# A change to a kernel

A Trainium2 kernel in Tile. Each change is traced through the code before it is run; then its result is given, and at the end why.

## The inputs

From the reference program:

~~~python
D_MODEL = 1024
BATCH = 1
SEQ = 1024
DEPTH = 1
CHUNK = 64
PLE_DIM = 256
HG_HEADS = 4
HG_DK = 128
HG_DV = 128
HG_WIDTH = HG_HEADS * HG_DV
SB_HEADS = 8
SB_DH = 64
SB_WIDTH = SB_HEADS * SB_DH
Q_BLOCK = 128
D_FF = 2816
CONV_W = 3
DN_ALPHA = (2 * DEPTH) ** 0.25
DN_BETA = (8 * DEPTH) ** -0.25
LN_EPS = 1e-5
RMS_EPS = 1e-6
F_FLOOR = 1e-30
SPLITS = (HG_HEADS * HG_DK, HG_HEADS * HG_DK, HG_WIDTH, HG_WIDTH,
          SB_WIDTH, SB_WIDTH, SB_WIDTH, D_MODEL, D_MODEL)
IN_COLS = int(sum(SPLITS))
SPLIT_IDX = tuple(int(v) for v in np.cumsum(SPLITS)[:-1])
kernel_name = "hgrn2_stickbreaking_gated_hybrid_deepnorm"
_drawn_inputs = setup_inputs
def setup_inputs(seed: int = 0) -> dict:
    key = jax.random.key(seed)
    ks = jax.random.split(key, 20)
    f32 = jnp.float32
    nrm = lambda k, shape, s: jax.random.normal(k, shape, f32) * s
    return {
        "x": nrm(ks[0], (BATCH, SEQ, D_MODEL), 1.0),
        "p": nrm(ks[1], (DEPTH, BATCH, SEQ, PLE_DIM), 1.0),
        "lb_logits": 1.0 + nrm(ks[2], (DEPTH, HG_HEADS * HG_DK), 0.1),
        "w_in": nrm(ks[3], (DEPTH, D_MODEL, IN_COLS), D_MODEL ** -0.5),
        "hg_norm_g": 1.0 + nrm(ks[4], (DEPTH, HG_WIDTH), 0.02),
        "w_a": nrm(ks[5], (DEPTH, HG_WIDTH, D_MODEL), HG_WIDTH ** -0.5),
        "w_b": nrm(ks[6], (DEPTH, SB_WIDTH, D_MODEL), SB_WIDTH ** -0.5),
        "w_out": nrm(ks[7], (DEPTH, D_MODEL, D_MODEL), DN_BETA * D_MODEL ** -0.5),
        "ln1_g": 1.0 + nrm(ks[8], (DEPTH, D_MODEL), 0.02),
        "ln1_b": nrm(ks[9], (DEPTH, D_MODEL), 0.02),
        "w_up": nrm(ks[10], (DEPTH, D_MODEL, 2 * D_FF), D_MODEL ** -0.5),
        "conv_w": nrm(ks[11], (DEPTH, CONV_W, 2 * D_FF), CONV_W ** -0.5),
        "conv_b": nrm(ks[12], (DEPTH, 2 * D_FF), 0.02),
        "w_down": nrm(ks[13], (DEPTH, D_FF, D_MODEL), DN_BETA * D_FF ** -0.5),
        "w_pe": nrm(ks[14], (DEPTH, PLE_DIM, D_MODEL), PLE_DIM ** -0.5),
        "w_pg": nrm(ks[15], (DEPTH, D_MODEL, D_MODEL), D_MODEL ** -0.5),
        "ln2_g": 1.0 + nrm(ks[16], (DEPTH, D_MODEL), 0.02),
        "ln2_b": nrm(ks[17], (DEPTH, D_MODEL), 0.02),
    }
def setup_inputs(seed=0):
    import zlib
    import numpy as np
    out = dict(_drawn_inputs(seed))
    spreads = {}
    factors = {'hg_norm_g': 23.948,
     'ln1_g': 3.068,
     'ln1_b': 2.923,
     'conv_b': 6.906,
     'ln2_g': 8.163,
     'ln2_b': 8.211}
    for name, (base, spread) in spreads.items():
        noise = np.random.default_rng([zlib.crc32(name.encode()), seed]).standard_normal(out[name].shape)
        drawn = base * np.exp(spread * noise) if base else spread * noise
        out[name] = __import__('jax').numpy.asarray(drawn.astype(out[name].dtype))
    for name, factor in factors.items():
        out[name] = (out[name] * factor).astype(out[name].dtype)
    return out
~~~

## The kernel

This version passes the check below. Parts that the changes do not touch are left out, as marked.

~~~python
from contextlib import ExitStack
import concourse.bass as bass
import concourse.tile as tile
from concourse import mybir
from concourse._compat import with_exitstack
F32 = mybir.dt.float32
F32R = mybir.dt.float32r
U8 = mybir.dt.uint8
AF = mybir.ActivationFunctionType
ALU = mybir.AluOpType
PSUM = bass.MemoryType.PSUM
P = 128
D = 1024
T = 1024
KB = D // P
NFF = 22
ALPHA = 2.0 ** 0.25
# ... lines 18 to 40 stand in the diff
    psC = ctx.enter_context(tc.tile_pool(name="psC", bufs=1, space=PSUM))
    psA = tc.alloc_tile_pool(name="psA", bufs=3, space=PSUM)
# ... lines 43 to 53 stand in the diff
        return psB.tile([P, 512], F32, tag="b", name=name)
    def Z(name):
        nz[0] += 1
        if nz[0] % 4 == 0:
            return psD.tile([P, 512], F32, tag="d", name=name)
        return B(name)
    def C(name):
        return psC.tile([P, 512], F32, tag="c", name=name)
    mm = nc.tensor.matmul
    def split(hi, lo, src):
# ... lines 64 to 81 stand in the diff
        else:
            order = [(h, k) for h in halves for k in range(nkb)]
        for h, k in order:
            c = slice(h * 512, h * 512 + 512)
            o = ps[:, c] if ps.shape[-1] == T else ps
            mm3(o, wh(k), wl(k), mh(k)[:, c], ml(k)[:, c], k == 0, k == nkb - 1)
    def unit_fm(u):
        hi, lo = u
        h3 = hi.rearrange("p (k c) -> p k c", c=P)
        l3 = lo.rearrange("p (k c) -> p k c", c=P)
        return (lambda k: h3[:, k, :]), (lambda k: l3[:, k, :])
# ... lines 93 to 101 stand in the diff
        nc.sync.dma_start(out=raw[:, cs], in_=src[:, cs])
        split(hi[:, cs], lo[:, cs], raw[:, cs])
    def load_x(k, cuts):
        xr = G(f"xr{k}")
        xh.append(X(f"xh{k}"))
        xl.append(X(f"xl{k}"))
        for c0, c1 in zip(cuts, cuts[1:]):
            nc.sync.dma_start(out=xr[:, c0:c1], in_=xT[k][:, c0:c1])
            split(xh[k][:, c0:c1], xl[k][:, c0:c1], xr[:, c0:c1])
    load_qk(0, slice(0, 256))
    load_x(0, (0, 512, 1024))
    load_qk(1, slice(0, 256))
    load_x(1, (0, 1024))
    load_qk(0, slice(256, 1024))
    load_x(2, (0, 1024))
    load_qk(1, slice(256, 1024))
    for k in range(3, KB):
# ... lines 119 to 122 left out
    sraw = H("sraw")
    nc.sync.dma_start(out=sraw[:, :P], in_=sbm)
    nc.scalar.copy(out=idm[:, 0, :], in_=ident)
    nc.scalar.copy(out=idm[:, 1, :], in_=sraw[:, :P])
    mhg = cst.tile([P, NM], U8, name="mhg")
    mraw = G("mraw")
# ... lines 129 to 136 left out
    cv = cst.tile([P, 2 * NFF, 4], F32, name="cv")
    nc.sync.dma_start(out=cv, in_=conv)
# ... lines 139 to 151 left out
    nc.vector.tensor_tensor(out=lex, in0=lbl, in1=lmax, op=ALU.subtract)
# ... lines 153 to 156 left out
    nc.vector.tensor_tensor(out=lsm, in0=lex, in1=lsum, op=ALU.mult)
    lb = cst.tile([P, 4], F32, name="lb")
    nc.vector.tensor_tensor(out=lb, in0=lsm, in1=lsm, op=ALU.subtract)
    omlb = cst.tile([P, 4], F32, name="omlb")
    nc.vector.tensor_scalar(out=omlb, in0=lb, scalar1=-1.0, scalar2=1.0, op0=ALU.mult, op1=ALU.add)
    XH, XL = (lambda k: xh[k]), (lambda k: xl[k])
    jobs = []
    state = {"job": 0, "chunk": 0, "credit": 0.0}
    CH = 0.65
    def add_fm(c, name, evac):
        job = {"name": name}
        def load():
            job["u"] = load_w(w_in[c], name)
        def part(i, h, ks):
            if h not in job:
                job[h] = A(f"pi_{name}{h}")
# ... lines 173 to 179 stand in the diff
        def out(h):
            evac(job[h], h, slice(h * 512, h * 512 + 512))
        job["evac"] = {7: lambda: out(0), 15: lambda: out(1)}
        jobs.append(job)
    def add_qk0(units, evacs):
        job = {"name": "k0", "load": lambda: None}
        def part(k):
            for i in range(2):
                wh, wl = unit_fm(units[i])
                for h in range(2):
                    if k == 0:
                        job[i, h] = Z(f"pi_qk{i}{h}")
                    cs = slice(h * 512, h * 512 + 512)
                    mm3(job[i, h], wh(k), wl(k), xh[k][:, cs], xl[k][:, cs], k == 0, k == KB - 1)
        def out():
            for i in range(2):
                for h in range(2):
                    evacs[i](job[i, h], h, slice(h * 512, h * 512 + 512))
        job["parts"] = [lambda k=k: part(k) for k in range(KB)]
        job["evac"] = {KB - 1: out}
        jobs.append(job)
    def add_tm(c, name, evac):
        job = {"name": name}
        def load():
            us = [load_w(w_in[c + i], f"{name}{i}") for i in range(2)]
            job["h"] = [u[0].rearrange("p (k c) -> p k c", c=256) for u in us]
            job["l"] = [u[1].rearrange("p (k c) -> p k c", c=256) for u in us]
        def part(tb, kq):
# ... lines 208 to 210 left out
            ts = slice(tb * P, tb * P + P)
            for k in (2 * kq, 2 * kq + 1):
                kh = k // 4
                wh, wl = job["h"][kh][:, k % 4, :], job["l"][kh][:, k % 4, :]
                mm(o, lhsT=xh[k][:, ts], rhs=wh, start=k == 0, stop=False)
                mm(o, lhsT=xl[k][:, ts], rhs=wh, start=False, stop=False)
                mm(o, lhsT=xh[k][:, ts], rhs=wl, start=False, stop=k == KB - 1)
        job["load"] = load
        job["parts"] = [(lambda tb=tb, kq=kq: part(tb, kq)) for tb in range(8) for kq in range(4)]
        job["evac"] = {8 * i + 7: (lambda i=i: evac(i, job["ps"])) for i in range(4)}
        jobs.append(job)
    def load_job(i):
        if i < len(jobs) and not jobs[i].get("loaded"):
            jobs[i]["loaded"] = True
            jobs[i]["load"]()
# ... lines 226 to 229 left out
        job, c = jobs[i], state["chunk"]
# ... lines 231 to 250 left out
        job = next(j for j in jobs if j["name"] == name)
# ... lines 252 to 268 left out
    def q_out(p):
        def evac(psq, h, c):
            if h == 0:
                qk[p] = (G(f"qsa{p}", F32R), G(f"qsb{p}", F32R))
            qa, qb = qk[p]
            nc.scalar.copy(out=qa[0:64, c], in_=psq[0:64])
            nc.vector.tensor_tensor(out=qa[64:128, c], in0=psq[0:64], in1=qa[0:64, c].bitcast(F32), op=ALU.subtract)
            nc.scalar.copy(out=qb[64:128, c], in_=psq[64:128])
            nc.vector.tensor_tensor(out=qb[0:64, c], in0=psq[64:128], in1=qb[64:128, c].bitcast(F32), op=ALU.subtract)
        return evac
    def k_out(p):
        def evac(psk, h, c):
            if h == 0:
                qk[p] = qk[p] + tuple(G(f"{nm}{p}", F32R) for nm in ("kca", "kcb", "kla", "klb"))
            ka, kb, la, lb_ = qk[p][2:]
            for hi, lo, r, ro in ((ka, la, slice(0, 64), slice(64, 128)), (kb, lb_, slice(64, 128), slice(0, 64))):
                nc.scalar.copy(out=hi[r, c], in_=psk[r])
                nc.vector.tensor_copy(out=hi[ro, c], in_=hi[r, c].bitcast(F32))
                for o in (r, ro):
                    nc.vector.tensor_tensor(out=lo[o, c], in0=psk[r], in1=hi[r, c].bitcast(F32), op=ALU.subtract)
# ... lines 289 to 293 left out
    def add_vb(half):
        def evac(tp, ps):
            pv = ps.rearrange("p (t h d) -> p t h d", t=2, h=4)
            for i in range(2):
                if tp == 0:
                    v2[2 * half + i] = []
                if tp % 2 == 0:
                    t = G(f"v2_{2 * half + i}{tp}", F32R)
                    v2[2 * half + i].append(t.rearrange("p (t h c) -> p t h c", t=4, h=2))
                dst = v2[2 * half + i][-1][:, 2 * (tp % 2):2 * (tp % 2) + 2]
                src = pv[:, :, 2 * i:2 * i + 2, :]
                nc.scalar.copy(out=dst[:, :, :, 0:64], in_=src)
                nc.vector.tensor_tensor(out=dst[:, :, :, 64:128], in0=src,
                                        in1=dst[:, :, :, 0:64].bitcast(F32), op=ALU.subtract)
# ... lines 308 to 312 left out
    def sb_weights(p, hd, tb, ws):
        r, ro, nm = sb_names(p, hd)
# ... lines 315 to 318 left out
        W = (tb + 1) * P
        ts = slice(tb * P, tb * P + P)
        f = G(f"f{nm}{tb}")
        be = G(f"be{nm}{tb}")
        for s0 in range(0, W, 512):
            s1 = min(s0 + 512, W)
# ... lines 325 to 338 left out
    def sb_apply(p, hd, i, ws):
        r, ro, nm = sb_names(p, hd)
        av = C(f"av{nm}{i}")
        def transposed(b):
# ... lines 343 to 350 left out
            wh, wl = H(f"wth{nm}{i}{b}", F32R), H(f"wtl{nm}{i}{b}", F32R)
# ... lines 352 to 373 left out
        nc.scalar.copy(out=tmp[r, :256], in_=av[ro, :256])
        nc.vector.tensor_tensor(out=ob[p][r, i * 256:i * 256 + 256], in0=av[r, :256], in1=tmp[r, :256], op=ALU.add)
    def stick_breaking():
        slots = [(p, hd, i) for p in range(4) for hd in range(2) for i in range(4)]
        prev = None
        for n, (p, hd, i) in enumerate(slots):
# ... lines 380 to 399 left out
            prev = (p, hd, i, ws)
        for _ in sb_apply(*prev):
# ... lines 402 to 404 left out
    def add_ia(half):
        def evac(tp, ps):
            if tp == 0:
                va[half] = []
            if tp % 2 == 0:
                va[half].append(G(f"va{half}{tp}").rearrange("p (a b) -> p a b", b=256))
            dst = va[half][-1][:, 2 * (tp % 2):2 * (tp % 2) + 2]
            nc.scalar.copy(out=dst[:, 0], in_=ps[:, 0:256])
            nc.vector.stream_shuffle(dst[:, 1], ps[:, 256:512], [31 - i for i in range(32)])
        add_tm(8 + 2 * half, f"ia{half}", evac)
    def add_ga(half):
        def evac(tp, ps):
            if tp == 0:
                sga[half] = []
            if tp % 2 == 0:
                sga[half].append(G(f"sga{half}{tp}").rearrange("p (a b) -> p a b", b=256))
            dst = sga[half][-1][:, 2 * (tp % 2):2 * (tp % 2) + 2].rearrange("p a b -> p (a b)")
            nc.scalar.activation(dst, ps, AF.Sigmoid)
            nc.vector.tensor_tensor(out=dst, in0=ps, in1=dst, op=ALU.mult)
# ... lines 424 to 447 left out
    def key_rows(kt, tot, m):
        k5 = kt.rearrange("p (c e t) -> p c e t", c=4, e=2)
        t5 = tot.rearrange("p (c e g) -> p c e g", c=4, e=2)
        up = lambda e: (k5[:, :, e].rearrange("p c (g two m) -> p c g two m", two=2, m=m)[:, :, :, 0],
# ... lines 452 to 461 left out
    def hg_gen(h):
# ... lines 463 to 469 left out
        a2 = acc.rearrange("p (c t) -> p c t", c=4)
# ... lines 471 to 553 left out
        for hf in range(2):
# ... lines 555 to 560 left out
        for hf in range(2):
# ... lines 562 to 580 left out
        for hf in range(2):
# ... lines 582 to 605 left out
        for hf in range(2):
# ... lines 607 to 635 left out
    def add_gb(j):
        def evac(ps, h, c):
            if h == 0:
                mg[j] = G(f"m{j}")
            nc.scalar.activation(mg[j][:, c], ps, AF.Sigmoid)
# ... lines 641 to 654 left out
    def gate_a(j):
        def evac(ps, h, c):
            if h == 0:
                sga_[j] = [H(f"sg{j}{i}") for i in range(2)]
            nc.scalar.activation(sga_[j][h], ps, AF.Sigmoid)
# ... lines 660 to 677 left out
    def ln_gen(get, c0, n, emit, name):
        cs = slice(c0, c0 + n)
# ... lines 680 to 686 left out
        pm = C(f"{name}pm")
        mm(pm[:, :n], lhsT=ones, rhs=sa[:, :n], start=True, stop=True)
        ms = H(f"{name}ms")
        nc.scalar.copy(out=ms[:, :n], in_=pm[:, :n])
        first = {}
        for j in range(8):
            if j % 4 == 3:
                nc.gpsimd.tensor_tensor(out=get(j)[:, cs], in0=get(j)[:, cs], in1=ms[:, :n], op=ALU.subtract)
            else:
                nc.vector.tensor_tensor(out=get(j)[:, cs], in0=get(j)[:, cs], in1=pm[:, :n], op=ALU.subtract)
            if j < 2:
                nc.scalar.activation((sa, sb)[j][:, :n], get(j)[:, cs], AF.Square)
            else:
                q = H(f"{name}q{j}")
                nc.scalar.activation(q[:, :n], get(j)[:, cs], AF.Square)
                s = sb if j % 2 else sa
                eng = nc.gpsimd if j % 2 else nc.vector
                eng.tensor_tensor(out=s[:, :n], in0=s[:, :n], in1=q[:, :n], op=ALU.add)
        nc.vector.tensor_tensor(out=sa[:, :n], in0=sa[:, :n], in1=sb[:, :n], op=ALU.add)
        yield
        pv = C(f"{name}pv")
        for b in range(nb):
            mm(pv[:, b:b + 1], lhsT=sa[:, b * P:b * P + P], rhs=one1, start=True, stop=True)
        ss = sm.tile([P, 8], F32, tag="ss", name=f"{name}ss")
        nc.vector.tensor_scalar(out=ss[:, 0:nb], in0=pv[:, 0:nb], scalar1=1.0 / D, scalar2=LN_EPS, op0=ALU.mult, op1=ALU.add)
        nc.gpsimd.tensor_tensor(out=ss[:, 4:4 + nb], in0=ss[:, 0:nb], in1=mhalf[:, 0:nb], op=ALU.pow)
        yield
        pr = C(f"{name}pr")
        for b in range(nb):
            mm(pr[:, b * P:b * P + P], lhsT=ss[:, 4 + b:5 + b].to_broadcast([P, P]), rhs=ident, start=True, stop=True)
        for j in range(8):
            nc.vector.tensor_tensor(out=get(j)[:, cs], in0=get(j)[:, cs], in1=pr[:, :n], op=ALU.mult)
# ... lines 719 to 722 left out
    add_ia(0), add_q(3), add_k(3)
    add_ga(0), add_hq(0)
    add_hq(1), add_ia(1)
    add_hq(2), add_ga(1)
    add_hq(3)
    for j in range(4):
        add_gb(j)
    with tc.manual_schedule(engines={mybir.EngineType.PE}):
        stick_breaking()
        hgrn()
# ... lines 733 to 748 stand in the diff
        for j in range(8):
            if j < 6:
                us.append(load_w(w_out[j + 2], f"wo{hf}{j + 2}"))
            elif j - 6 < len(more):
                us.append(load_w(*more[j - 6]))
            wh, wl = unit_fm(us[j])
            ps = A(f"wo{hf}{j}")
            for k in range(KB):
                if (j, k) in hooks:
                    hooks[j, k]()
                mt = mgs[k][hf]
# ... lines 760 to 846 stand in the diff
            ys[cs.start] = X(f"y{cs.start}{j}").bitcast(F32).rearrange("p (j c) -> p j c", j=4)
        c0 = max(c for c in cuts if c <= j)
        y, r = ys[cs.start], R(j)[:, cs]
        o = y[:, j - c0, :]
        if how == "a":
            nc.scalar.activation(o, r, AF.Identity, bias=b2[:, j:j + 1], scale=g2[:, j:j + 1])
        else:
            eng = nc.vector if how == "v" else nc.gpsimd
# ... lines 855 to 958 stand in the diff
            self.sa, self.sb = X(self.nm + "sa").bitcast(F32), X(self.nm + "sb").bitcast(F32)
        def add(self, j):
            cs, s = self.cs, (self.sa, self.sb)[j % 2]
            if j < 2:
                return
            eng = nc.vector if j >= 6 else nc.gpsimd
            eng.tensor_tensor(out=s[:, :Q], in0=(R(j - 2)[:, cs] if j < 4 else s[:, :Q]), in1=R(j)[:, cs], op=ALU.add)
        def mean(self):
            self.pm = pm = B(self.nm + "pm")
            mm(pm[:, :Q], lhsT=ones, rhs=self.sa[:, :Q], start=True, stop=False)
            mm(pm[:, :Q], lhsT=ones, rhs=self.sb[:, :Q], start=False, stop=True)
        def centre(self):
            cs = self.cs
            ms = X(self.nm + "ms").bitcast(F32)
            nc.scalar.copy(out=ms[:, :Q], in_=self.pm[:, :Q])
            for j in range(8):
                r = R(j)[:, cs]
                if j % 4 == 3:
                    nc.gpsimd.tensor_tensor(out=r, in0=r, in1=ms[:, :Q], op=ALU.subtract)
                else:
                    nc.vector.tensor_tensor(out=r, in0=r, in1=self.pm[:, :Q], op=ALU.subtract)
                if j < 2:
                    nc.scalar.activation((self.sa, self.sb)[j][:, :Q], r, AF.Square)
                else:
                    q = X(f"{self.nm}q{j}").bitcast(F32)
                    nc.scalar.activation(q[:, :Q], r, AF.Square)
                    s = (self.sa, self.sb)[j % 2]
                    eng = nc.gpsimd if j % 2 else nc.vector
                    eng.tensor_tensor(out=s[:, :Q], in0=s[:, :Q], in1=q[:, :Q], op=ALU.add)
        def var(self):
            self.pv = pv = B(self.nm + "pv")
            for b in range(Q // P):
                for i, s in enumerate((self.sa, self.sb)):
                    mm(pv[:, b:b + 1], lhsT=s[:, b * P:b * P + P], rhs=one1, start=i == 0, stop=i == 1)
            self.rstd(pv)
        def rstd(self, v):
            nb = Q // P
            self.ss = ss = sm.tile([P, 8], F32, tag="ss", name=self.nm + "ss")
            nc.vector.tensor_scalar(out=ss[:, 0:nb], in0=v[:, 0:nb], scalar1=1.0 / D, scalar2=LN_EPS, op0=ALU.mult, op1=ALU.add)
            nc.gpsimd.tensor_tensor(out=ss[:, 4:4 + nb], in0=ss[:, 0:nb], in1=mhalf[:, 0:nb], op=ALU.pow)
        def spread(self):
            self.pr = pr = C(self.nm + "pr")
            for b in range(Q // P):
                mm(pr[:, b * P:b * P + P], lhsT=self.ss[:, 4 + b:5 + b].to_broadcast([P, P]), rhs=ident, start=True, stop=True)
# ... lines 1003 to 1007 left out
    class Rows:
        def __init__(self, i):
            self.i, self.nm = i, f"rw{i}"
            self.cs = slice(2 * Q + i * P, 2 * Q + i * P + P)
            self.ps = []
            self.st = sm.tile([P, 2, 6], F32, tag="st", name=self.nm + "st", bufs=3)
        def half(self, h):
            ps = (B if self.i % 2 else lambda n: psA2.tile([P, T], F32, tag="a2", name=n)[:, 0:512])(f"{self.nm}{h}")
# ... lines 1016 to 1043 left out
    with tc.manual_schedule(engines={mybir.EngineType.PE}):
        old = older = None
        for q in range(2):
            new = Norm(q)
            cs = slice(q * Q, q * Q + Q)
            for j in range(8):
                if j % 2 == 0:
                    t = psA2.tile([P, T], F32, tag="a2", name=f"dl{q}{j}")
                ps = t[:, 512 * (j % 2):512 * (j % 2) + Q]
                js = slice(j * P, j * P + P)
# ... lines 1054 to 1089 left out
def _assemble(outT, outR):
    import numpy as np
    y = np.concatenate([np.asarray(outT).reshape(1024, 512).T, np.asarray(outR).reshape(512, 1024)])
    return np.ascontiguousarray(y)[None]
def _consts():
    import numpy as np
    t = np.arange(128)
    sbm = np.where(t[None, :] >= t[:, None], np.float32(-1e30), np.float32(0))
    r = t[:, None]
    m0, m1, m1d, mh = [], [], [], []
    for e in range(2):
        s = r // 32 * 32 + 31 - r % 32 if e else r
        b = np.arange(32)[None, :]
        m2 = np.zeros((128, 32, 3), bool)
        m2[:, :, 0] = s == 4 * b + 1
        m2[:, :, 1:] = ((s == 4 * b) | (s == 4 * b + 1))[:, :, None]
        m0.append(s == (t - t % 2)[None, :])
        m1.append(m2.reshape(128, 96))
        m1d.append(s == 4 * b + 3)
        c = np.arange(64)[None, :]
        mh.append(np.stack([(r // m % 2 == e) & (s // m == 2 * (c // m)) for m in (4, 8, 16)], axis=1))
    hgm = np.concatenate(m0 + m1 + m1d + [np.concatenate(mh, axis=2).reshape(128, 384)], axis=1).astype(np.float32)
    return sbm, hgm, np.eye(128, dtype=np.float32)
def _layout(x, p, lb_logits, w_in, hg_norm_g, w_a, w_b, w_out, ln1_g, ln1_b, w_up, conv_w, conv_b,
            w_down, w_pe, w_pg, ln2_g, ln2_b):
    import numpy as np
    ca = np.ascontiguousarray
    def blocks(w):
        k, n = w.shape
        return w.reshape(k // 128, 128, n // 128, 128).transpose(2, 1, 0, 3)
    x, p = np.asarray(x), np.asarray(p)
    w = np.asarray(w_in)[0]
    fm = blocks(w).reshape(44, 128, 1024)
    tm = w.reshape(2, 4, 128, 22, 256).transpose(3, 0, 2, 1, 4).reshape(44, 128, 1024)
    wi = np.concatenate([fm[0:8], tm[8:16], fm[16:24], tm[24:28], fm[28:44]])
    def pair(w, n):
        b = blocks(np.asarray(w)[0])
        j, _, k, c = b.shape
        return ca(b.reshape(j // n, n, 128, k, c).transpose(0, 2, 1, 3, 4).reshape(j // n, 128, n * k * c))
    def col(v, n):
        return np.asarray(v)[0].reshape(n, 128).T
    cols = np.concatenate([col(ln1_g, 8), col(ln1_b, 8), col(ln2_g, 8), col(ln2_b, 8),
                           col(hg_norm_g, 4), col(lb_logits, 4)], axis=1)
    cw = np.asarray(conv_w)[0].reshape(3, 44, 128).transpose(2, 1, 0)
    cb = np.asarray(conv_b)[0].reshape(44, 128).T[:, :, None]
    sbm, hgm, idn = _consts()
    return dict(
        xT=ca(x[0].T).reshape(8, 128, 1024),
# ... lines 1138 to 1144 stand in the diff
def kernel(**inputs):
    import numpy as np
    import concourse.bacc as bacc
    from concourse.bass_utils import run_bass_kernel_spmd
    nc = bacc.Bacc("TRN2", target_bir_lowering=False, num_devices=1, dynamic_dma_scratch_size=1024)
    arrays, args = {}, {}
    for name, a in _layout(**inputs).items():
        arrays[f"in_{name}"] = a
        args[name] = nc.dram_tensor(f"in_{name}", a.shape, mybir.dt.from_np(a.dtype), kind="ExternalInput").ap()
    for name, shape in _SHAPES.items():
        args[name] = nc.dram_tensor(name, shape, F32, kind="ExternalOutput").ap()
    with tile.TileContext(nc) as tc:
        layer_kernel(tc, **args)
    r = run_bass_kernel_spmd(nc, [arrays], core_ids=[0])
    return _assemble(**{name: r.results[0][name] for name in _SHAPES})
~~~

## The check

Each version is built for the chip and then run in the instruction-level simulator with its race detector on. The run must end, and the outputs must be finite and agree with the reference within bounds. A version can fail by a data race, a semaphore race, a deadlock, NaN or inf, wrong values, a read of memory that it has not written, or a refusal by the build. The simulator fills memory that was never written with NaN and refuses most reads of bytes that still belong to an earlier tile. Tile gives a tile its slot at its first write; tiles of one tag take their slots in the order in which the code first writes them, while other ready work may be reordered; a deadlock over slots is found when the kernel is built.

## Change 1, to the kernel above

~~~diff
--- before.py
+++ after.py
@@ -18,23 +18,23 @@
 LN_EPS = 1e-5
 RMS_EPS = 1e-6
 F_FLOOR = 1e-30
-GELU_A = 2.0 * 0.7978845608028654
-GELU_B = GELU_A * 0.044715
-GROUP = 2
-LAST = 4
+NP = 3
+NG = 3
+NS = 2 * NP * NG
+AHEAD = 5
 NM = 896
 WW = 1.0
 TT = 3
 LAG = 2
 PATTERN = "wwawaw"
 @with_exitstack
-def layer_kernel(ctx, tc, xT, pT, w_in, w_a, w_b, w_out, w_up, w_down, w_pe, w_pg,
+def layer_kernel(ctx, tc, xT, pT, w_in, w_a, w_b, w_out, w_up, w_dn, w_down, w_pe, w_pg,
                  cols, conv, sbm, hgm, idn, g2r, b2r, outT, outR):
     nc = tc.nc
     cst = ctx.enter_context(tc.tile_pool(name="cst", bufs=1))
-    xp = ctx.enter_context(tc.tile_pool(name="xp", bufs=16))
-    wp = ctx.enter_context(tc.tile_pool(name="wp", bufs=2))
-    gp = ctx.enter_context(tc.tile_pool(name="gp", bufs=27))
+    wp = ctx.enter_context(tc.tile_pool(name="wp", bufs=7))
+    gp = ctx.enter_context(tc.tile_pool(name="gp", bufs=39))
+    dr = ctx.enter_context(tc.tile_pool(name="dr", bufs=1, space=bass.MemoryType.DRAM))
     hp = ctx.enter_context(tc.tile_pool(name="hp", bufs=6))
     sm = ctx.enter_context(tc.tile_pool(name="sm", bufs=4))
     psB = ctx.enter_context(tc.tile_pool(name="psB", bufs=3, space=PSUM))
@@ -43,11 +43,15 @@
     psD = tc.alloc_tile_pool(name="psD", bufs=1, space=PSUM)
     nz = [3]
     def X(name):
-        return xp.tile([P, T], F32R, tag="x", name=name)
+        return gp.tile([P, T], F32R, tag="g", name=name)
     def G(name, dt=F32, shape=None):
         return gp.tile(shape or [P, T], dt, tag="g", name=name)
     def H(name, dt=F32):
         return hp.tile([P, 512], dt, tag="h", name=name)
+    def W(name, dt=F32R):
+        return wp.tile([P, T], dt, tag="w", name=name)
+    def WR(name):
+        return wp.tile([P, T], F32, tag="wr", name=name, bufs=4)
     def A(name):
         return psA.tile([P, 512], F32, tag="a", name=name)
     def B(name):
@@ -64,18 +68,18 @@
         nc.scalar.copy(out=hi, in_=src)
         nc.vector.tensor_tensor(out=lo, in0=src, in1=hi.bitcast(F32), op=ALU.subtract)
     def load_w(src, name, view=None):
-        raw = wp.tile([P, T], F32, tag="wr", name="wr_" + name)
+        raw = WR("wr_" + name)
         nc.sync.dma_start(out=raw, in_=src)
-        hi = wp.tile([P, T], F32R, tag="wh", name="wh_" + name, bufs=3)
-        lo = wp.tile([P, T], F32R, tag="wl", name="wl_" + name, bufs=3)
+        hi = W("wh_" + name)
+        lo = W("wl_" + name)
         nc.scalar.copy(out=hi, in_=raw)
         for c in (slice(0, 512), slice(512, T)):
             nc.vector.tensor_tensor(out=lo[:, c], in0=raw[:, c], in1=hi[:, c].bitcast(F32), op=ALU.subtract)
         return hi, lo
-    def mm3(ps, ah, al, bh, bl, start, stop):
-        mm(ps, lhsT=ah, rhs=bh, start=start, stop=False)
-        mm(ps, lhsT=ah, rhs=bl, start=False, stop=False)
-        mm(ps, lhsT=al, rhs=bh, start=False, stop=stop)
+    def mm3(ps, ah, al, bh, bl, start, stop, more=False):
+        mm(ps, lhsT=ah, rhs=bh, start=start, stop=False, skip_group_check=more)
+        mm(ps, lhsT=ah, rhs=bl, start=False, stop=False, skip_group_check=more)
+        return mm(ps, lhsT=al, rhs=bh, start=False, stop=stop, skip_group_check=more)
     def proj(ps, wh, wl, mh, ml, nkb, halves=(0, 1), kb_outer=False):
         if kb_outer:
             order = [(h, k) for k in range(nkb) for h in halves]
@@ -93,9 +97,9 @@
     xh, xl = [], []
     wqk = []
     for c, nm in ((16, "q0"), (20, "k0")):
-        raw = wp.tile([P, T], F32, tag="wr", name="wr_" + nm)
-        hi = wp.tile([P, T], F32R, tag="wh", name="wh_" + nm, bufs=3)
-        lo = wp.tile([P, T], F32R, tag="wl", name="wl_" + nm, bufs=3)
+        raw = WR("wr_" + nm)
+        hi = W("wh_" + nm)
+        lo = W("wl_" + nm)
         wqk.append((w_in[c], raw, hi, lo))
     def load_qk(i, cs):
         src, raw, hi, lo = wqk[i]
@@ -173,7 +177,7 @@
             wh, wl = unit_fm(job["u"])
             cs = slice(h * 512, h * 512 + 512)
             for k in ks:
-                mm3(job[h], wh(k), wl(k), xh[k][:, cs], xl[k][:, cs], k == 0, k == KB - 1)
+                job["last"] = mm3(job[h], wh(k), wl(k), xh[k][:, cs], xl[k][:, cs], k == 0, k == KB - 1)
         parts = [(h, (k,)) for h in range(2) for k in range(8)]
         job["load"] = load
         job["parts"] = [(lambda i=i, h=h, ks=ks: part(i, h, ks)) for i, (h, ks) in enumerate(parts)]
@@ -733,16 +737,35 @@
         need("gb3")
     merge_b(4)
     merge_a()
-    rt = [G(f"r{i}") for i in range(8)]
+    def after(dma, inst):
+        tc.add_manual_dep(dma.ins, inst.ins.name, mybir.DependencyInfo(mybir.DependencyClass.Sync, mybir.DependencyReason.DATA),
+                          reason="buffers of the stage before")
+    rt = [G(f"r{j}") for j in range(8)]
     R = lambda j: rt[j]
+    gt7 = next(j for j in jobs if j["name"] == "gt7")["last"]
     for j in range(8):
-        nc.gpsimd.tensor_tensor(out=R(j), in0=xh[j].bitcast(F32), in1=xl[j].bitcast(F32), op=ALU.add)
-    x1h, x1l = [None] * 8, [None] * 8
+        after(nc.sync.dma_start(out=R(j), in_=xT[j]), gt7)
+    def split_form(t, src, n=512):
+        split(t[:, 0:n], t[:, n:2 * n], src)
+    xf = {}
     def x1_emit(j, cs):
-        if x1h[j] is None:
-            x1h[j], x1l[j] = X(f"x1h{j}"), X(f"x1l{j}")
         nc.scalar.activation(R(j)[:, cs], R(j)[:, cs], AF.Identity, bias=b1[:, j:j + 1], scale=g1[:, j:j + 1])
-        split(x1h[j][:, cs], x1l[j][:, cs], R(j)[:, cs])
+        nm = ("11", "12", "21", "22")[2 * (cs.start // 512) + j // 4]
+        xf[nm, j % 4] = X(f"x{nm}{j % 4}")
+        split_form(xf[nm, j % 4], R(j)[:, cs])
+    def x1_part(k, hf):
+        t = xf["12"[hf] + "12"[k // 4], k % 4]
+        return t[:, 0:512], t[:, 512:1024]
+    def sums(forms, k, a11, a12, a21, a22, name):
+        t, u = G(f"{name}t"), G(f"{name}u")
+        s1, s2, s3, s4 = t[:, 0:512], t[:, 512:1024], u[:, 0:512], u[:, 512:1024]
+        nc.gpsimd.tensor_tensor(out=s1, in0=a21, in1=a22, op=ALU.add)
+        nc.vector.tensor_tensor(out=s2, in0=s1, in1=a11, op=ALU.subtract)
+        nc.gpsimd.tensor_tensor(out=s3, in0=a11, in1=a21, op=ALU.subtract)
+        nc.vector.tensor_tensor(out=s4, in0=a12, in1=s2, op=ALU.subtract)
+        for nm, s in (("s2", s2), ("s3", s3), ("s1", s1), ("s4", s4)):
+            forms[nm, k] = X(name + nm)
+            split_form(forms[nm, k], s)
     def w_out_half(hf, hooks, more=()):
         cs = slice(hf * 512, hf * 512 + 512)
         us = [load_w(w_out[j], f"wo{hf}{j}") for j in range(2)]
@@ -760,87 +783,205 @@
                 mm3(ps, wh(k), wl(k), mt[:, 0:512], mt[:, 512:1024], k == 0, k == KB - 1)
             nc.vector.scalar_tensor_tensor(out=R(j)[:, cs], in0=R(j)[:, cs], scalar=ALPHA, in1=ps, op0=ALU.mult, op1=ALU.add)
         return us[8:]
-    X1H, X1L = (lambda k: x1h[k]), (lambda k: x1l[k])
-    def split_p(hi, lo, src):
-        nc.scalar.copy(out=hi, in_=src)
-        nc.gpsimd.tensor_tensor(out=lo, in0=src, in1=hi.bitcast(F32), op=ALU.subtract)
-    def load_g(src, name, spare=False):
-        raw = G("wr_" + name) if spare else wp.tile([P, T], F32, tag="wr", name="wr_" + name)
+    def load_g(src, name):
+        raw = WR("wr_" + name)
         nc.sync.dma_start(out=raw, in_=src)
         hi, lo = G("h" + name, F32R), G("l" + name, F32R)
-        split_p(hi, lo, raw)
+        nc.scalar.copy(out=hi, in_=raw)
+        nc.gpsimd.tensor_tensor(out=lo, in0=raw, in1=hi.bitcast(F32), op=ALU.subtract)
         return hi, lo
-    def up(c, name):
-        wh, wl = unit_fm(load_w(w_up[c], name))
-        ps = psA2.tile([P, T], F32, tag="a2", name=name)
-        proj(ps, wh, wl, X1H, X1L, KB)
-        return ps
-    def conv_up(c, name, ps):
-        o = G("c" + name)
-        nc.scalar.activation(o, ps, AF.Identity, bias=cv[:, c, 3:4], scale=cv[:, c, 2:3])
-        nc.vector.scalar_tensor_tensor(out=o[:, 1:], in0=ps[:, :T - 1], scalar=cv[:, c, 1:2], in1=o[:, 1:], op0=ALU.mult, op1=ALU.add)
-        nc.vector.scalar_tensor_tensor(out=o[:, 2:], in0=ps[:, :T - 2], scalar=cv[:, c, 0:1], in1=o[:, 2:], op0=ALU.mult, op1=ALU.add)
-        return o
-    def ups(b):
-        return up(b, f"uv{b}"), up(NFF + b, f"ug{b}")
-    def ff_block(b, pv=None):
-        if pv is None:
-            val = conv_up(b, f"uv{b}", up(b, f"uv{b}"))
-            gt = conv_up(NFF + b, f"ug{b}", up(NFF + b, f"ug{b}"))
-        else:
-            val = conv_up(b, f"uv{b}", pv[0])
-            gt = conv_up(NFF + b, f"ug{b}", pv[1])
-        u = G(f"gu{b}")
-        nc.scalar.activation(u, gt, AF.Square)
-        nc.vector.tensor_scalar(out=u, in0=u, scalar1=GELU_B, scalar2=GELU_A, op0=ALU.mult, op1=ALU.add)
-        nc.vector.tensor_tensor(out=u, in0=u, in1=gt, op=ALU.mult)
-        nc.scalar.activation(u, u, AF.Sigmoid)
-        nc.gpsimd.tensor_tensor(out=val, in0=val, in1=gt, op=ALU.mult)
-        nc.vector.tensor_tensor(out=val, in0=val, in1=u, op=ALU.mult)
-        gh, gl = G(f"gh{b}", F32R), G(f"gl{b}", F32R)
-        split(gh, gl, val)
-        return gh, gl
-    def ff_block_halves(b):
-        us = {nm: unit_fm(load_w(w_up[c], f"{nm}{b}")) for nm, c in (("ug", NFF + b), ("uv", b))}
-        val, gt = G(f"cuv{b}"), G(f"cug{b}")
-        gh, gl = G(f"gh{b}", F32R), G(f"gl{b}", F32R)
-        pss = {}
-        for h in range(2):
-            cs = slice(h * 512, h * 512 + 512)
-            for nm, c, o in (("ug", NFF + b, gt), ("uv", b, val)):
-                ps = (B if (h, nm) != (1, "uv") else C)(f"{nm}{b}{h}")
-                pss[h, nm] = ps
-                proj(ps, us[nm][0], us[nm][1], X1H, X1L, KB, halves=(h,))
-                nc.scalar.activation(o[:, cs], ps, AF.Identity, bias=cv[:, c, 3:4], scale=cv[:, c, 2:3])
-                for d in (1, 2):
-                    w = cv[:, c, 2 - d:3 - d]
-                    a = o[:, h * 512 + d:h * 512 + 512]
-                    nc.vector.scalar_tensor_tensor(out=a, in0=ps[:, :512 - d], scalar=w, in1=a, op0=ALU.mult, op1=ALU.add)
-                    if h:
-                        a = o[:, 512:512 + d]
-                        nc.vector.scalar_tensor_tensor(out=a, in0=pss[0, nm][:, 512 - d:], scalar=w, in1=a, op0=ALU.mult, op1=ALU.add)
-            u = H(f"gu{b}{h}")
-            nc.scalar.activation(u, gt[:, cs], AF.Square)
-            nc.vector.tensor_scalar(out=u, in0=u, scalar1=GELU_B, scalar2=GELU_A, op0=ALU.mult, op1=ALU.add)
-            nc.vector.tensor_tensor(out=u, in0=u, in1=gt[:, cs], op=ALU.mult)
-            nc.scalar.activation(u, u, AF.Sigmoid)
-            nc.gpsimd.tensor_tensor(out=val[:, cs], in0=val[:, cs], in1=gt[:, cs], op=ALU.mult)
-            nc.vector.tensor_tensor(out=val[:, cs], in0=val[:, cs], in1=u, op=ALU.mult)
-            split(gh[:, cs], gl[:, cs], val[:, cs])
-        return gh, gl
-    def load_down(b):
-        return load_g(w_down[b], f"d{b}")
-    nd = [0]
-    def down(bs, gs, ds, c0, n):
-        cs = slice(c0, c0 + n)
+    pp, pe_u, pl, last_pg = [], [], [], {}
+    rd = dr.tile([8, P, T], F32, name="rd")
+    gd = dr.tile([NFF, P, T], F32, name="gd")
+    def pe_part(j):
+        pl.append(G(f"pl{j}"))
+        e4 = [t.rearrange("p (j k c) -> p j k c", j=4, k=2) for t in pe_u[j // 4]]
+        for hf in range(2):
+            pe = B(f"pe{j}{hf}")
+            proj(pe, lambda k: e4[0][:, j % 4, k, :], lambda k: e4[1][:, j % 4, k, :],
+                 lambda k: pp[k][0], lambda k: pp[k][1], 2, halves=(hf,))
+            nc.scalar.copy(out=pl[j][:, hf * 512:hf * 512 + 512], in_=pe)
+    def pg_part(j, u, hf):
+        cs = slice(hf * 512, hf * 512 + 512)
+        ps = psS.tile([P, 512], F32, tag="s", name=f"pg{j}{hf}")
+        wh, wl = unit_fm(u)
+        for k in range(KB):
+            last_pg[j, hf] = mm3(ps, wh(k), wl(k), *x1_part(k, hf), k == 0, k == KB - 1)
+        sg = H(f"psg{j}{hf}")
+        nc.scalar.activation(sg, ps, AF.Sigmoid)
+        nc.vector.tensor_tensor(out=pl[j][:, cs], in0=pl[j][:, cs], in1=sg, op=ALU.mult)
+        if hf:
+            nc.vector.scalar_tensor_tensor(out=pl[j], in0=R(j), scalar=ALPHA, in1=pl[j], op0=ALU.mult, op1=ALU.add)
+            nc.sync.dma_start(out=rd[j], in_=pl[j])
+    def x1_sums(k):
+        q = lambda j, hf: R(j)[:, hf * 512:hf * 512 + 512]
+        sums(xf, k, q(k, 0), q(k + 4, 0), q(k, 1), q(k + 4, 1), f"x{k}")
+    with tc.manual_schedule(engines={mybir.EngineType.PE}):
+        w_out_half(0, {})
+        l0 = ln_gen(R, 0, 512, x1_emit, "l10")
+        next(l0)
+        step = lambda g: (lambda: next(g, None))
+        pre = {(0, 3): step(l0), (3, 2): step(l0), (4, 0): step(l0)}
+        for i in range(4):
+            src, lst, nm = ((pT[i], pp, f"p{i}") if i < 2 else (w_pe[i - 2], pe_u, f"pe{i}"))
+            pre[i + 3, 4] = lambda src=src, lst=lst, nm=nm: lst.append(load_g(src, nm))
+        wg = w_out_half(1, pre, ((w_pg[0], "pg0"), (w_pg[1], "pg1")))
+        psD.release()
+        psA.release()
+        psS = tc.alloc_tile_pool(name="psS", bufs=4, space=PSUM, reuse_waits="tile")
+        l1 = ln_gen(R, 512, 512, x1_emit, "l11")
+        next(l1)
         for j in range(8):
-            js = slice(j * P, j * P + P)
-            nd[0] += 1
-            ps = (C if nd[0] % 4 == 0 else B)(f"d{bs[0]}{j}{c0}")
-            for i in range(len(bs)):
-                mm3(ps[:, :n], ds[i][0][:, js], ds[i][1][:, js], gs[i][0][:, cs], gs[i][1][:, cs],
-                    i == 0, i == len(bs) - 1)
-            nc.vector.tensor_tensor(out=R(j)[:, cs], in0=R(j)[:, cs], in1=ps[:, :n], op=ALU.add)
+            pe_part(j)
+            if j in (1, 6, 7):
+                next(l1, None)
+        for k in range(4):
+            x1_sums(k)
+        for j, hf in ((0, 0), (1, 0), (2, 0), (0, 1), (1, 1), (2, 1)) + tuple((j, hf) for j in range(3, 8) for hf in range(2)):
+            if hf == 0 and j > 1:
+                wg.append(load_w(w_pg[j], f"pg{j}"))
+            pg_part(j, wg[j], hf)
+    BANK = {1: "a", 6: "a", 5: "a", 3: "a", 2: "b", 7: "e", 4: "e"}
+    FORM = {1: "11", 2: "12", 3: "s4", 4: "22", 5: "s1", 6: "s2", 7: "s3"}
+    class Chain:
+        def __init__(self, name, srcs, n, forms):
+            self.name, self.srcs, self.n, self.forms, self.ps, self.w, self.last = name, srcs, n, forms, {}, {}, {}
+        def load(self, gate=None):
+            n, nm = self.n, self.name
+            ra, rb = WR(f"ra{nm}"), WR(f"rb{nm}")
+            for t, s in zip((ra, rb), self.srcs):
+                d = nc.sync.dma_start(out=t[:, 0:2 * n], in_=s)
+                if gate is not None:
+                    after(d, gate)
+            ta = wp.tile([P, T], F32, tag="ta", name=f"ta{nm}", bufs=1)
+            self.raw = {1: ra[:, 0:n], 2: ra[:, n:2 * n], 5: rb[:, 0:n], 3: rb[:, n:2 * n], 6: ta[:, 0:n], 7: ta[:, n:2 * n],
+                        4: ra[:, n:2 * n]}
+        def form(self, i):
+            r, sub = self.raw, lambda o, a, b: nc.gpsimd.tensor_tensor(out=o, in0=a, in1=b, op=ALU.subtract)
+            self.w[i] = t = W(f"w{i}{self.name}")
+            if i == 2:
+                sub(r[7], r[3], r[5])
+                sub(r[5], r[5], r[1])
+                sub(r[6], r[3], r[5])
+            split_form(t, r[i], self.n)
+            if i == 6:
+                sub(r[4], r[2], r[6])
+        def bank(self, c):
+            if c not in self.ps:
+                self.ps[c] = {"a": lambda n: psS.tile([P, 512], F32, tag="s", name=n), "b": B, "e": C}[c](f"s{c}{self.name}")
+            return self.ps[c]
+        def prod(self, i):
+            ps = self.bank(BANK[i])
+            w, n = self.w[i], self.n
+            nk = n // P
+            for k in range(nk):
+                t = self.forms[FORM[i], k]
+                self.last[i] = mm3(ps, w[:, k * P:k * P + P], w[:, n + k * P:n + k * P + P], t[:, 0:512], t[:, 512:1024],
+                        k == 0 and i in (1, 2, 7), k == nk - 1, i not in (1, 2, 7))
+            self.evac(i, ps)
+    class Up(Chain):
+        def __init__(self, b):
+            super().__init__(f"u{b}", (w_up[b], w_up[NFF + b]), 512, xf)
+            self.b = b
+        def evac(self, i, ps):
+            b = self.b
+            if i in (1, 6, 7):
+                s = H(f"s{i}_{b}")
+                setattr(self, f"s{i}", s)
+                nc.scalar.copy(out=s, in_=ps)
+            elif i == 2:
+                self.hv = G(f"hv{b}")
+                self.last[2] = nc.vector.tensor_tensor(out=self.hv[:, 0:512], in0=self.s1, in1=ps, op=ALU.add)
+            elif i == 5:
+                self.hg = G(f"hg{b}")
+                nc.vector.tensor_tensor(out=self.hg[:, 512:1024], in0=self.s7, in1=ps, op=ALU.add)
+            elif i == 4:
+                nc.vector.tensor_tensor(out=self.hv[:, 512:1024], in0=self.s6, in1=ps, op=ALU.add)
+                self.val = self.conv(self.hv, b, "v")
+            else:
+                nc.scalar.copy(out=self.hg[:, 0:512], in_=ps)
+                gt = self.conv(self.hg, NFF + b, "g")
+                nc.scalar.activation(gt, gt, AF.Gelu_apprx_tanh)
+                nc.vector.tensor_tensor(out=gt, in0=gt, in1=self.val, op=ALU.mult)
+                nc.sync.dma_start(out=gd[b], in_=gt)
+        def conv(self, h, c, nm):
+            o = G(f"o{nm}{self.b}")
+            nc.scalar.activation(o, h, AF.Identity, bias=cv[:, c, 3:4], scale=cv[:, c, 2:3])
+            nc.vector.scalar_tensor_tensor(out=o[:, 1:], in0=h[:, :T - 1], scalar=cv[:, c, 1:2], in1=o[:, 1:], op0=ALU.mult, op1=ALU.add)
+            nc.vector.scalar_tensor_tensor(out=o[:, 2:], in0=h[:, :T - 2], scalar=cv[:, c, 0:1], in1=o[:, 2:], op0=ALU.mult, op1=ALU.add)
+            return o
+    class Down(Chain):
+        def __init__(self, g, j, forms):
+            src = w_dn[g, j]
+            super().__init__(f"d{g}{j}", (src[:, 0:2 * NP * P], src[:, 2 * NP * P:4 * NP * P]), NP * P, forms)
+            self.g, self.j = g, j
+        def evac(self, i, ps):
+            for j, h in {1: ((0, 0),), 6: ((0, 1),), 5: ((4, 1),), 3: ((4, 0),), 2: ((0, 0),), 7: ((4, 1),), 4: ((0, 1),)}[i]:
+                r = R(self.j + j)[:, h * 512:h * 512 + 512]
+                nc.vector.tensor_tensor(out=r, in0=r, in1=ps, op=ALU.add)
+    raws = {}
+    def down_raws(g, o, gate):
+        for i in range(NP):
+            b = 2 * (g * NP + i) + o
+            raws[g, i, o] = G(f"gr{b}")
+            after(nc.sync.dma_start(out=raws[g, i, o], in_=gd[b]), gate)
+    def down_forms(g, forms):
+        def put(nm, i, s):
+            forms[nm, i] = X(f"g{nm}{g}{i}")
+            split_form(forms[nm, i], s)
+        lo, hi = slice(0, 512), slice(512, 1024)
+        for o, nm in ((0, "11"), (1, "12")):
+            for i in range(NP):
+                put(nm, i, raws[g, i, o][:, lo])
+        for i in range(NP):
+            sums(forms, i, raws[g, i, 0][:, lo], raws[g, i, 1][:, lo], raws[g, i, 0][:, hi], raws[g, i, 1][:, hi], f"g{g}{i}")
+        for i in range(NP):
+            put("22", i, raws[g, i, 1][:, hi])
+    def reload(j, gate):
+        rt[j] = G(f"rr{j}")
+        after(nc.sync.dma_start(out=rt[j], in_=rd[j]), gate)
+    forms = [{} for _ in range(NG)]
+    ups = [Up(b) for b in range(NFF)]
+    downs = [[Down(g, j, forms[g]) for j in range(4)] for g in range(NG)]
+    chains = ups + [d for ds in downs for d in ds]
+    gs, ds = [], []
+    hooks = {(ups[-1], 1): lambda m: (down_raws(0, 0, m), reload(0, m), reload(4, m)),
+             (ups[-1], 2): lambda m: (down_raws(0, 1, m), down_forms(0, forms[0]))}
+    for j in range(1, 4):
+        hooks[downs[0][j - 1], 2] = lambda m, j=j: (reload(j, m), reload(j + 4, m))
+    for g in range(1, NG):
+        hooks[downs[g - 1][2], 1] = lambda m, g=g: (down_raws(g, 0, m), down_raws(g, 1, m), down_forms(g, forms[g]))
+    def last_blocks(m):
+        for i in range(NS, NFF):
+            raws = G(f"gr{i}"), G(f"dr{i}")
+            for raw, src in zip(raws, (gd[i], w_down[i - NS])):
+                after(nc.sync.dma_start(out=raw, in_=src), m)
+            for lst, nm, raw in zip((gs, ds), "gd", raws):
+                lst.append((X(f"{nm}h{i}"), X(f"{nm}l{i}")))
+                split(*lst[-1], raw)
+    hooks[downs[-1][1], 1] = last_blocks
+    seq = []
+    for n in range(len(chains) + 1):
+        for m, i in ((n, 1), (n - 1, 5), (n, 2), (n - 1, 4), (n, 6), (n - 1, 3), (n, 7)):
+            if 0 <= m < len(chains):
+                seq.append((chains[m], i))
+    chains[0].load(last_pg[5, 1])
+    with tc.manual_schedule(engines={mybir.EngineType.PE}):
+        for m in range(-AHEAD, len(seq)):
+            if m + AHEAD < len(seq):
+                c, i = seq[m + AHEAD]
+                c.form(i)
+                if i == 1 and c is not chains[-1]:
+                    chains[chains.index(c) + 1].load()
+            if m >= 0:
+                c, i = seq[m]
+                c.prod(i)
+                if (c, i) in hooks:
+                    hooks[c, i](c.last[i])
+    psS.release()
+    psA2 = ctx.enter_context(tc.tile_pool(name="psA2", bufs=2, space=PSUM, reuse_waits="tile"))
+    bs = list(range(NS, NFF))
+    Q = 256
     ys = {}
     def y_emit(j, cs, how, cuts):
         if j in cuts:
@@ -855,104 +996,6 @@
             eng.tensor_scalar(out=o, in0=r, scalar1=g2[:, j:j + 1], scalar2=b2[:, j:j + 1], op0=ALU.mult, op1=ALU.add)
         if j + 1 in cuts or j == 7:
             nc.sync.dma_start(out=outT[c0:j + 1, :, cs].rearrange("j p c -> p j c"), in_=y[:, :j + 1 - c0, :])
-    pp, pe_u = [], []
-    sgs = {}
-    def pg_part(j, u, hf, ks):
-        if (j, hf) not in sgs:
-            sgs[j, hf] = B(f"pg{j}{hf}")
-        cs = slice(hf * 512, hf * 512 + 512)
-        wh, wl = unit_fm(u)
-        for k in ks:
-            mm3(sgs[j, hf], wh(k), wl(k), x1h[k][:, cs], x1l[k][:, cs], k == 0, k == KB - 1)
-    def ple_rest(j, hf):
-        cs = slice(hf * 512, hf * 512 + 512)
-        sg = H(f"psg{j}{hf}")
-        nc.scalar.activation(sg, sgs[j, hf], AF.Sigmoid)
-        e4 = [t.rearrange("p (j k c) -> p j k c", j=4, k=2) for t in pe_u[j // 4]]
-        pe = B(f"pe{j}{hf}")
-        proj(pe, lambda k: e4[0][:, j % 4, k, :], lambda k: e4[1][:, j % 4, k, :],
-             lambda k: pp[k][0], lambda k: pp[k][1], 2, halves=(hf,))
-        nc.vector.tensor_tensor(out=sg, in0=pe, in1=sg, op=ALU.mult)
-        nc.vector.scalar_tensor_tensor(out=R(j)[:, cs], in0=R(j)[:, cs], scalar=ALPHA, in1=sg, op0=ALU.mult, op1=ALU.add)
-    with tc.manual_schedule(engines={mybir.EngineType.PE}):
-        w_out_half(0, {})
-        l0 = ln_gen(R, 0, 512, x1_emit, "l10")
-        next(l0)
-        step = lambda g: (lambda: next(g, None))
-        pre = {(0, 3): step(l0), (3, 2): step(l0), (4, 0): step(l0)}
-        for i in range(4):
-            src, lst, nm = ((pT[i], pp, f"p{i}") if i < 2 else (w_pe[i - 2], pe_u, f"pe{i}"))
-            pre[i + 3, 4] = lambda src=src, lst=lst, nm=nm: lst.append(load_g(src, nm, True))
-        wg0, wu0 = w_out_half(1, pre, ((w_pg[0], "pg0"), (w_up[0], "uv0")))
-        psD.release()
-        psA.release()
-        psA2 = ctx.enter_context(tc.tile_pool(name="psA2", bufs=2, space=PSUM, reuse_waits="tile"))
-        wg = [wg0]
-        l1 = ln_gen(R, 512, 512, x1_emit, "l11")
-        next(l1)
-        wu = [wu0, load_w(w_up[NFF], "ug0")]
-        pu0 = [psA2.tile([P, T], F32, tag="a2", name=f"{n}0") for n in ("uv", "ug")]
-        def up0(i, hf, ks):
-            wh, wl = unit_fm(wu[i])
-            cs = slice(hf * 512, hf * 512 + 512)
-            for k in ks:
-                mm3(pu0[i][:, cs], wh(k), wl(k), x1h[k][:, cs], x1l[k][:, cs], k == 0, k == KB - 1)
-        pg_part(0, wg[0], 0, range(0, 6))
-        next(l1)
-        pg_part(0, wg[0], 0, range(6, 8))
-        up0(0, 0, range(8))
-        wg.append(load_g(w_pg[1], "pg1"))
-        ple_rest(0, 0)
-        up0(1, 0, range(8))
-        next(l1)
-        pg_part(1, wg[1], 0, range(0, 3))
-        next(l1, None)
-        pg_part(1, wg[1], 0, range(3, 8))
-        ple_rest(1, 0)
-        for k in range(KB):
-            up0(0, 1, (k,))
-            up0(1, 1, (k,))
-        for j in range(8):
-            u = wg[j] if j < 2 else load_w(w_pg[j], f"pg{j}")
-            for hf in range(2):
-                if (j, hf) not in sgs:
-                    pg_part(j, u, hf, range(8))
-                    ple_rest(j, hf)
-    groups = [[2 * i, 2 * i + 1] for i in range((NFF - LAST) // 2)] + [list(range(NFF - LAST, NFF))]
-    prev = None
-    for bs in groups:
-        last = bs is groups[-1]
-        gs = [ff_block(bs[0], pu0 if bs[0] == 0 else None)]
-        if prev is not None:
-            for hf in range(2):
-                down(*prev, hf * 512, 512)
-        ds = [load_down(b) for b in bs[:2]]
-        for b in bs[1:-1] if last else bs[1:]:
-            gs.append(ff_block(b))
-        if last:
-            ds.append(load_down(bs[2]))
-            gs.append(ff_block_halves(bs[3]))
-            ds.append(load_w(w_down[bs[3]], "dlast"))
-        prev = (bs, gs, ds)
-    bs, gs, ds = prev
-    Q = 256
-    def down_last(q, pair):
-        cs = slice(q * Q, q * Q + Q)
-        pss = []
-        if pair is None:
-            pair = (7,)
-        if len(pair) == 2:
-            t = psA2.tile([P, T], F32, tag="a2", name=f"dl{q}{pair[0]}")
-            pss = [t[:, 0:Q], t[:, 512:512 + Q]]
-        else:
-            pss = [B(f"dl{q}{pair[0]}")[:, :Q]]
-        for j, ps in zip(pair, pss):
-            js = slice(j * P, j * P + P)
-            for i in range(len(bs)):
-                mm3(ps, ds[i][0][:, js], ds[i][1][:, js], gs[i][0][:, cs], gs[i][1][:, cs],
-                    i == 0, i == len(bs) - 1)
-        for j, ps in zip(pair, pss):
-            nc.vector.tensor_tensor(out=R(j)[:, cs], in0=R(j)[:, cs], in1=ps, op=ALU.add)
     class Norm:
         def __init__(self, q):
             self.q, self.cs, self.nm = q, slice(q * Q, q * Q + Q), f"l2{q}"
@@ -1138,7 +1181,9 @@
         pT=ca(p[0, 0].T).reshape(2, 128, 1024),
         w_in=ca(wi), w_a=pair(w_a, 2), w_b=pair(w_b, 2),
         w_out=pair(w_out, 1), w_up=pair(w_up, 1),
-        w_down=ca(np.asarray(w_down)[0].reshape(22, 128, 1024)),
+        w_dn=ca(np.asarray(w_down)[0, :128 * NS].reshape(NG, NP, 2, 128, 2, 4, 128).transpose(0, 5, 3, 4, 2, 1, 6)
+                .reshape(NG, 4, 128, 4 * NP * 128)),
+        w_down=ca(np.asarray(w_down)[0, 128 * NS:].reshape(22 - NS, 128, 1024)),
         w_pe=pair(w_pe, 4), w_pg=pair(w_pg, 1),
         cols=ca(cols), conv=ca(np.concatenate([cw, cb], axis=2)),
         sbm=sbm, hgm=hgm, idn=idn, g2r=ca(np.asarray(ln2_g)[0:1]), b2r=ca(np.asarray(ln2_b)[0:1]))
~~~

### Trace

1. The hunks, in order.
- Constants: `NP = 3`, `NG = 3`, `NS = 18`, `AHEAD = 5`, new argument `w_dn`.
- Pools: `xp` removed; `wp` 7 slots; `gp` 39 slots, now serving `X`; DRAM pool `dr`.
- `W` (tag w, 7 slots) and `WR` (tag wr, 4 slots) replace wh, wl, wr.
- `mm3` gains `more` and returns its last matmul; `job["last"]` records it.
- `R(j)` is reloaded from `xT` by a gated DMA; `xf` holds hi|lo forms.
- New `pe_part`, `pg_part`, `rd`, `gd`, `psS`; Strassen chains `Up` and `Down`; `psA2` opens later.
- Old FFN and PLE code removed.
- `_layout`: `w_dn`, shortened `w_down`.

2. SBUF per partition. Before: (16+27)×4 KiB, wr 8, wh/wl 24, hp 12, total 216 KiB. After: g 156, w 28, wr 16, ta 4, hp 12, total 216 KiB. There is no growth.

3. PSUM. psB 3 + psC 1 + psA 3 + psD 1 = 8 banks. After the releases psS takes 4, then psA2 takes 2×2 banks: 8 each time. Peak chain tiles: "a" of chains n−1 and n (2 of 4), b one, e one. The e tile opens at (n,7) and its last read is at (n,4), before (n+1,7): psC's one slot suffices.

4. Up algebra. A11 = x rows 0–511, tokens 0–511; A12 rows 512+; A21, A22 the later tokens. `x1_sums` passes `q(k,0), q(k+4,0), q(k,1), q(k+4,1)`, matching. `w_up[b]` is p,(k c): columns 0:512 are k 0–3. So r1=B11, r2=B21, r5=B12, r3=B22. In `form(2)`: r7=B22−B12, r5=B12−B11=T1, r6=B22−T1=T2. After form 6, r4=B21−T2=−T4. Products: P1=A11B11, P2=A12B21, P3=S4B22, P4=A22(B21−T2), P5=S1T1, P6=S2T2, and P7=S3T3 with s3=A11−A21, T3=B22−B12. Winograd: C11=P1+P2; U2=P1+P6; U3=U2+P7; C12=U2+P5+P3; C21=U3−A22T4; C22=U3+P5.

5. Up evacuation. Per chain the order is 1,2,6,7,5,4,3. Bank a: s1=P1; s6=P1+P6=U2; after 5, U2+P5; after 3, C12. `hv[:,0:512]`=s1+P2=C11. `hg[:,512:]`=s7+(U2+P5)=C22. Bank e: P7, then P7+P4; `hv[:,512:]`=s6+that=U3−A22T4=C21. `hg[:,0:512]`=C12. All four agree. `self.val` is made at i=4, before i=3 uses it.

6. Accumulation bits. `start` is set only for i in (1,2,7), the first write in each tile, and each tile owns a full bank. The Trainium skill, "PSUM — Partial Sum Buffer", states that the last flag changes nothing and that a synchronised read mid-group is allowed; Tile orders those reads against the next matmul. `skip_group_check` covers 6,5,4,3.

7. Down evacuation reads the running banks. Does each add use increments or totals? The banks hold totals. Column block B·1 is output j, B·2 is j+4; h is the token half.
- (0,0) gets i=1: P1, and i=2: P2. Sum C11.
- (0,1) gets i=6: U2, and i=4: P7+P4. Sum C21.
- (4,1) gets i=7: P7, and i=5: U2+P5. Sum C22.
- (4,0) gets i=3: C12.
Correct. Layout: dims (g,i,o,p,e,j,c) transposed to (g,j,p,e,o,i,c). So ra is e=0 with o=0 then o=1 (B11, B21), rb e=1; `down_raws` uses b=2(3g+i)+o, the same row block. With n=384, `t[:,0:768]`, lo at `n + k*P`, nk=3: consistent. Output column e×512+j×128 is block j+4e.

8. Raw buffers. `form(2)` of chain n reads r1 after form 1 split it, and r2 is split in form 2 before being overwritten at form 6. The ta slot: chain n's last ta reads are forms 6 and 7; chain n+1 first writes ta at its form 2, later in `seq`. One slot closes. wr: chain n−1's rb lives to form (n−1,3), which follows form (n,1), where `load()` of n+1 is traced. That is up to 6 tiles for 4 slots. Does it deadlock? The load of n+1 waits for ra(n−1), freed at form (n−1,4), and rb(n−1), freed at form (n−1,3). Those forms need w slots, freed by PE products. In code order forms are 5 ahead with 7 slots, so w closes no cycle here. Among what the products need are xf, psS and H, none behind that DMA. In code order, the `gd[b]` store follows the waiting load, but freeing wr does not need it. No cycle for the Up chains.

9. Down phase queue. Load d00 is traced at form (u21,1); d01 at form (d00,1), m+5, five steps before prod (d00,1). In `seq`, (d00,1) is followed by (u21,5),(d00,2),(u21,4),(d00,6),(u21,3),(d00,7). The hooks fire at prod (u21,1) and (u21,2), which come 7 and 5 positions before (d00,1). So forms[0] is filled in time, and gd[0..5] were stored long before. `reload(0)`, `reload(4)` precede d00's evac; d0(j−1)'s i=2 hook reloads j and j+4 before (d0j,1). Later groups are hooked at `downs[g-1][2]`, ahead of their use. gd[17] is stored at (u17,3), before any g=2 read. `last_blocks` reads gd[18..21]; gd[21] is stored at (u21,3).

10. `Up.evac` sets `self.last[2]` to a vector op, but `prod` assigns `self.last[i]` before `evac`, so the gate for (u21,2) is that add. It is a valid earlier instruction.

11. g slots. PLE phase: R 8, xf 16+16 sums (32 in all with the four base forms: 16 base, 16 sums)? Recount: base forms 11,12,21,22 × 4 = 16; sums s1–s4 × 4 = 16; total 32. With R 8 that is 40, above 39, before pl 8, pp 4, pe_u 4.

12. Is it really simultaneous? `pg_part` needs all 16 base forms until j=7, and R(j) and pl[j] until `(j,1)`. The sums are traced before `pg_part`, but a sum tile only takes a slot at first write. Tiles of tag g are first written in code order; `pg_part` writes no new g tile. So the sums may stall while `pg_part` proceeds, provided the base forms exist. At that point: R 8, base 16, pl 8 = 32, pp/pe_u 8 freed after pe_part(7). But pl7 is written at j=7 before the last `next(l1)` emits forms 21 and 22: R 8 + forms 8 + pp/pe 8 + pl 8 = 32, then pp/pe free and 8 more forms: 32. Fits. x1_sums(0) takes t,u +4 = 38, frees 2; x1_sums(1) takes t,u (38), one form, then stalls. `pg_part(0,1)` frees R0 and pl0, R0 having been read by sums(0); pl1 next, and so on. Its ACT and DVE work is reorderable ready work. `pg_part` overwrites pl, not R, so the sums read unscaled x1. Step 11's excess resolves by waiting: R(k), R(k+4) free once sums(k) t,u are written.

13. Up phase: 28 forms (21 freed) + hv, hg, ov, og across two chains, at most 8: 36. At u21: raws 3, rr 2, then 3 more raws and forms[0]; the xf forms free as u21 finishes, which needs hg21 and ov/og21, written after `down_forms` in code order. At (u21,2): xf live for 6,7,5,4,3 of u21 (s2,s3,s1,22,s4: 20; 11 and 12 free), u20's hv and hg 2 (val and og pending), hv21 1, rr 2, raws 6: 31. forms[0] needs 21 plus temporaries before og20 (written at (u20,3), after the hook) can be written. PE's manual order: (u20,4),(u21,6),(u20,3),(u21,7) run; s2 and s3 free (8). hv20/ov20 are allocated later too, so live is xf 20 + hv20, hg20, hv21 + 8 = 31; minus 8 gives 23. Then (d00,1) needs only 11 forms; (u21,5) frees s1 in PE, (d00,2), (u21,4) frees 22 on PE if H and PSUM allow. s7_21's copy needs bank e, held until evac (u20,4), a write into existing hv20, fine. Forms 21 with raws freeing fit within 39. No cycle, though the margin is thin.

14. Operands: GpSimd ops touch SBUF only; DVE ops take one PSUM input; all DMAs are F32 to F32. `Gelu_apprx_tanh` replaces the same tanh form. Lines 1054–1089, using `gs`, `ds`, `bs`, are left out; the names keep their shape.

15. Weighing. The algebra and reads close. The riskiest place is g-slot pressure at `x1_sums` and the (u21,2) hook, closed by the frees of R/pl and xf. Strassen rounding with split operands stays near fp32. The forecast is a pass, with deadlock the leading alternative.

Verdict before the run: it passes the check (chance of passing: 62 in 100).

### Result

The version deadlocked.

~~~text
DeadlockException: Deadlock detected!
Tile g11s1_11885 (needed by I-11886, InstTensorCopy from kernel.py::68) is waiting for a slot of tag 'g' of pool 'gp' (bufs=39); all of that tag's slots are held by g00s1_11443, g00s2_11437, g00s3_11440, g00s4_11446, g01s1_11461, g01s2_11455, g01s3_11458, g01s4_11464, g02s1_11479, g02s2_11473, g02s3_11476, g02s4_11482, g10s1_11867, g10s2_11861, g10s3_11864, g10s4_11870, g1110_11837, g1111_11840, g1112_11843, g11s2_11879, g11s3_11882, g11t_11873, g11u_11874, g1210_11846, g1211_11849, g1212_11852, g2200_11485, g2201_11488, g2202_11491, gr10_11829, gr11_11835, gr7_11831, gr9_11833, rr0_11363, rr1 [cut]
Tile w6d10_12099 (needed by I-12100, InstTensorCopy from kernel.py::68) is waiting for a slot of tag 'w' of pool 'wp' (bufs=7); all of that tag's slots are held by w1d10_12038, w2d10_12070, w3d02_12011, w4d03_12086, w5d03_12057, w6d03_11996, w7d03_12025.
Tile rbd11_12042 (needed by I-12044, InstDMACopy from kernel.py::853) is waiting for a slot of tag 'wr' of pool 'wp' (bufs=4); all of that tag's slots are held by rad10_11934, rad11_12041, rbd03_11735, rbd10_11935.
If the tiles on a line above must be live at the same time, raise bufs= for their tag or give some of them another tag.
  line 1201, in kernel: with tile.TileContext(nc) as tc:
~~~

## Trying a fix

`g11s1` is a group 1 form and finds all 39 g slots taken. The list is cut after `rr1`; 33 names precede `rr0`, leaving six slots, which fits `rr0`, `rr1`, `rr2`, `rr4`, `rr5`, `rr6`. `hooks[downs[g - 1][2], 1]` traces group 1's forms at (d02,1), but `reload(3)` and `reload(7)` only at (d02,2). First writes keep code order, so `rr3` waits behind `g11s1`. The evacuation of (d03,1) needs `rr3`, and (d03,6) must follow it in the same bank. The held `w6d03` shows that product pending; the group 0 forms it and later products read stay held. That closes the cycle. The w and wr lines follow from the stopped PE. Tracing both reloads before these forms, by moving the group hook to product 6, suffices, and key 2 would overwrite the reload hook.

~~~diff
--- before.py
+++ after.py
@@ -951,5 +951,5 @@
         hooks[downs[0][j - 1], 2] = lambda m, j=j: (reload(j, m), reload(j + 4, m))
     for g in range(1, NG):
-        hooks[downs[g - 1][2], 1] = lambda m, g=g: (down_raws(g, 0, m), down_raws(g, 1, m), down_forms(g, forms[g]))
+        hooks[downs[g - 1][2], 6] = lambda m, g=g: (down_raws(g, 0, m), down_raws(g, 1, m), down_forms(g, forms[g]))
     def last_blocks(m):
         for i in range(NS, NFF):
~~~

With 21 group 0 forms, eight reloads fit in 29 slots; six raws make 35 and four new forms 39. Waiting there is harmless, because d02 and d03 need no further g tile and their products free the old forms. Group 2 follows the same count, and `last_blocks` ends at 24 slots. A later fault may hide in the left-out final stage or in the values, so a pass is likely but not sure. Chance of passing: 71 in 100.

The patched version passed the check.

The run confirms that tracing the group's forms after `reload(3)` and `reload(7)` removes the cycle; the patched version was not run on a chip. The change stays whole. Group 1's raw loads and forms give up some of their lead, being gated on product 6. Group 2's hook moved too, though no reload remains to be traced there, and no run shows that it had to move.

## Why change 1 failed

The deciding rule is Tile's, as the check states it: tiles of one tag are first written in the order in which the code writes them. A free slot cannot go to a later reload first.

Before the change the residual tiles in `rt` took their slots once, at first writes traced ahead of the feed-forward blocks, and were updated in place from then on. An add into `R(j)` never waited for a new slot.

On a chip. The build stops while the instructions are being ordered, so no program exists and nothing reaches a chip.

The trace in hindsight. Step 9 went wrong: "d0(j−1)'s i=2 hook reloads j and j+4 before (d0j,1). Later groups are hooked at `downs[g-1][2]`, ahead of their use." Both statements hold as code order, but each hook was tested only against its own reader, not against the other's first writes in the same tag.

Step 13 counted g slots in the Up phase and at the handover from u21 to group 0; no step counted the handover from group 0 to group 1. There, with base forms 11 and 12 of group 0 already freed, 15 old forms, six reloaded tiles and 21 new forms make 42 against 39, even before raws and sum temporaries. The frees stood behind `reload(3)`, as `seq`, `hooks` and `Down.evac` show.

Step 12's last sentence is also false: `R(k)` and `R(k+4)` are freed only after `pg_part` for the same block and `hf` 1 has read them too. Step 13 is wrong that `hv20` is allocated later: `hv20` is first written in the evacuation of (u20,2), which `seq` places before the (u21,2) hook, and the same sentence counts it as live. The tight spots that step 15 named, `x1_sums` and the (u21,2) hook, stand unchanged in the patched version.

To carry over. When hooks allocate tiles of one shared tag ahead of use, count the slots at every handover between groups, not only the first. Check that no tile which the older group needs in order to free the slots that a batch must wait for is first written, in code order, after that batch.
